# A change to a kernel

A Trainium2 kernel in raw Bass. Each change is traced through the code before it is run; then its result is given, and at the end why.

## The inputs

From the reference program:

~~~python
D_MODEL = 2048
BATCH = 1
SEQ = 256
DEPTH = 1
DEC_BATCH = 8
DEC_SEQ = 1
PAST_LEN = 2048
PAGE_SIZE = 128
HEAD_DIM = 64
ATT_W = D_MODEL // 4
RWKV_W = (3 * D_MODEL) // 8
CONV_W = D_MODEL - ATT_W - RWKV_W
ATT_HEADS = ATT_W // HEAD_DIM
RWKV_HEADS = RWKV_W // HEAD_DIM
W_LORA = 64
A_LORA = 64
G_LORA = 128
RWKV_PROJ = 3 * RWKV_W + W_LORA + A_LORA + G_LORA
MIX_PROJ = 3 * ATT_W + RWKV_PROJ + 3 * CONV_W
D_FF = ((8 * D_MODEL) // 3 + 255) // 256 * 256
CONV_K = 3
DILATION_GROUPS = ((128, 1), (512, 4), (2048, 16))
SWA_BUF = 2048
NORM_EPS = 1e-6
RWKV_GN_EPS = 64e-5
kernel_name = "hybrid_rwkv7_dilated_swa_shortconv_step"
~~~

The reference program's inputs, by name, type and shape:

~~~text
x_prompt: float32 [1, 256, 2048]
x_sample: float32 [8, 1, 2048]
cache_swa_k: float32 [1, 8, 2048, 8, 64]
cache_swa_v: float32 [1, 8, 2048, 8, 64]
state_wkv: float32 [1, 8, 12, 64, 64]
state_shift: float32 [1, 8, 2560]
state_conv: float32 [1, 8, 2, 768]
ffn1_norm: float32 [1, 2048]
ffn1_w_gate: float32 [1, 2048, 5632]
ffn1_w_up: float32 [1, 2048, 5632]
ffn1_w_down: float32 [1, 5632, 2048]
mix_norm: float32 [1, 2048]
w_in: float32 [1, 2048, 6400]
q_norm: float32 [1, 64]
k_norm: float32 [1, 64]
rwkv_mu: float32 [1, 2560]
rwkv_w0: float32 [1, 768]
rwkv_w2: float32 [1, 64, 768]
rwkv_a0: float32 [1, 768]
rwkv_a2: float32 [1, 64, 768]
rwkv_g2: float32 [1, 128, 768]
rwkv_k_k: float32 [1, 768]
rwkv_k_a: float32 [1, 768]
rwkv_r_k: float32 [1, 12, 64]
rwkv_ln_w: float32 [1, 768]
rwkv_ln_b: float32 [1, 768]
conv_w: float32 [1, 3, 768]
conv_b: float32 [1, 768]
w_out: float32 [1, 2048, 2048]
ffn2_norm: float32 [1, 2048]
ffn2_w_gate: float32 [1, 2048, 5632]
ffn2_w_up: float32 [1, 2048, 5632]
ffn2_w_down: float32 [1, 5632, 2048]
~~~

## The kernel

This version passes the check below. Parts that the changes do not touch are left out, as marked.

~~~python
from contextlib import ExitStack
import numpy as np
import concourse.bass as bass
from concourse import mybir
F32 = mybir.dt.float32
F32R = mybir.dt.float32r
U32 = mybir.dt.uint32
ACT = mybir.ActivationFunctionType
ALU = mybir.AluOpType
AX = mybir.AxisListType
P = 128
D = 2048
FF = 5632
MIX = 6400
T = 256
NB = 8
N = T + NB
KT = D // P
FT = FF // P
MT = MIX // P
CK = 4
CW = 2 * P
RING = 4
RW = 768
RT = RW // P
H = 12
C = 64
PAST = 2048
# ... lines 29 to 31 left out
DILATIONS = (1, 4, 16)
SPAN = 128
GU_PER, DN_PER, IN_PER, OUT_PER = 8, 12, 4, 4
GU1 = 0
DN1 = GU1 + GU_PER * FT // 2
IN = DN1 + DN_PER * KT // 2
OUT_K0 = (0, 12, 4, 8)
OUT = IN + IN_PER * MT // 2
# ... lines 40 to 47 left out
def tables():
# ... lines 49 to 52 left out
    mult = ((dist >= 0) & (dist <= SPAN)).astype(np.float32)
    for dil in DILATIONS[1:]:
# ... lines 55 to 57 left out
    blk = np.kron(np.eye(2), np.ones((C, C))).astype(np.float32)
# ... lines 59 to 68 left out
    for bj in range(32):
        for par in range(2):
            for g, dil in enumerate(DILATIONS):
                alibi[bj, par, g] = -slope(2 * (bj % 4) + par) * dil * (P - np.arange(P))
# ... lines 73 to 83 stand in the diff
    ctx = ExitStack()
    base = 16512
    placed = {}
    def at(name, shape, dt, off):
        placed[name] = off
        return nc.alloc_sbuf_tensor_at(name, shape, dt, offset=base + off)
# ... lines 90 to 93 left out
    M0 = 66048
# ... lines 95 to 98 left out
    E0 = M0 + 126720
# ... lines 100 to 110 left out
    ones = at("ones", [P, P], F32, K0 + 3680)
    eps = at("eps", [P, 4], F32, K0 + 4192)
    vrowb = at("vrowb", [68, P], F32, K0 + 4224)
    ident, blk = cb[:, 0:P], cb[:, P:2 * P]
    ep, gep = eps[:, 0:1], eps[:, 1:2]
# ... lines 116 to 121 left out
    mixH = at("mixH", [P, KT, N], F32R, M0)
    mixL = at("mixL", [P, KT, N], F32R, M0 + 16896)
    A0 = M0
    PB = M0 + 40128
    pj = at("pj", [P, MT, N], F32, PB)
# ... lines 127 to 130 left out
    zoT = at("zoT", [60, P], F32, E0 + 6144)
# ... lines 132 to 136 left out
    rq = at("rq", [P, 8, N], F32, A0 + 23552)
    qkr = at("qkr", [96, P], F32, A0 + 32000)
# ... lines 139 to 145 stand in the diff
    osm = at("osm", [P, 64], F32, A0 + 38144)
    sa = at("sa", [32, 2, 385], F32, E0 + 8448)
    calb = at("calb", [32, 768], F32, E0 + 11552)
    pex = at("pex", [32, 2, 64], F32, E0 + 5632)
    psf = at("psf", [P, 32], F32, E0 + 5504)
    shc = at("shc", [P, 180], F32, E0 + 4224)
# ... lines 152 to 157 left out
    cgat = at("cgat", [96, 50], F32, E0 + 3680)
    smal = at("smal", [96, 66], F32, E0 + 3936)
    G = RT * N * 4
    PR = PB + 12 * N * 4
    aT = at("aT", [P, RT, N], F32, PB)
    bT = at("bT", [P, RT, N], F32, PB + G)
    F0 = PB + 32 * N * 4
    gg = at("gg", [P, RT, N], F32, F0)
    bv = at("bv", [P, RT, N], F32, M0 + 33792)
# ... lines 167 to 170 left out
    kk = at("kk", [P, RT, N], F32, L0 + 3 * G)
    t1 = at("t1", [P, RT, N], F32, L0 + 4 * G)
    t2 = at("t2", [P, RT, N], F32, L0 + 5 * G)
# ... lines 174 to 179 stand in the diff
    sv = at("sv", [96, 6, C], F32, M0 + 5760)
    ycat = at("ycat", [96, 2, C], F32, M0 + 7296)
    cm = at("cm", [P, 16, C], F32, E0 + 8448)
# ... lines 183 to 196 left out
    ps = ctx.enter_context(nc.psum_tensor("ps", [P, 8, 512], F32))
    sems = {}
    def S(name):
        if name not in sems:
            sems[name] = ctx.enter_context(nc.semaphore(name))
        return sems[name]
    q_dram = nc.dram_tensor("q_rows", (4 * NB, P), F32, kind="Internal").ap()
    s_dram = nc.dram_tensor("wkv_rows", (6 * 48, P), F32, kind="Internal").ap()
# ... lines 205 to 216 left out
    def head(act, nk, first, per, i, k, fresh=False):
        act.wait_ge(S(f"landed{k % RING}"), i * (16 * (per // RING)) + 16 * (first // RING + k // RING + 1))
        if not fresh:
            act.wait_ge(S("chunk_used"), number(first, per, i, k) - RING + 1)
        nc.scalar.activation(wH[:, k % RING, 0:nk, :], raw[:, k % RING, 0:nk, :], ACT.Copy
                             ).then_inc(S("head_made"), 1)
    def tail(dve, nk, first, per, i, k):
        dve.wait_ge(S("head_made"), number(first, per, i, k) + 1)
        nc.vector.tensor_tensor(wL[:, k % RING, 0:nk, :], raw[:, k % RING, 0:nk, :],
                                wH[:, k % RING, 0:nk, :].bitcast(F32), ALU.subtract
                                ).then_inc(S("tail_made"), 1)
# ... lines 228 to 301 left out
        def step(i, fresh=False):
            for k in range(GU_PER):
                load(sp, views[name + ("_w_gate" if k < 4 else "_w_up")], CK * (k % 4), CK, i, gu, GU_PER, i, k,
                     fresh=fresh and k < RING)
        step(0, fresh=u == 0)
# ... lines 307 to 366 left out
    def act_in(act):
# ... lines 368 to 375 left out
        beside = {
# ... lines 377 to 380 left out
            14: [lambda: act_exp(act, 0), lambda: act_exp(act, 1)],
# ... lines 382 to 388 stand in the diff
                head(act, CK, IN, IN_PER, i, k)
            for part in beside.get(i, []):
# ... lines 391 to 555 left out
    def pe_in(pe):
# ... lines 557 to 566 left out
        beside = {
# ... lines 568 to 577 left out
# ... lines 578 to 586 stand in the diff
            for k in range(4):
                products(pe, xH, xL, CK * k, CK, 2 * (i % 2), k == 0, k == 3, IN, IN_PER, i, k)
# ... lines 589 to 680 left out
    def vec(name, j=0, n=1):
        return vcol[:, 1, VB[name] + j:VB[name] + j + n]
# ... lines 683 to 685 left out
    def link(ins, dve):
        chain[0] += 1
        ins.then_inc(S("vector_step"), 1)
        dve.wait_ge(S("vector_step"), chain[0])
    def linked(instrs, dve):
        for ins in instrs:
            chain[0] += 1
# ... lines 693 to 704 stand in the diff
# ... lines 705 to 711 left out
    def pe_shift(pe):
        pe.wait_ge(S("conv_state"), 2)
        pe.wait_ge(S("projected"), MT // 2 - 1)
        nc.tensor.transpose(ps[0:60, 3, 0:P], zo[:].rearrange("p c r -> p (c r)"), ident
                            ).then_inc(S("conv_turned"), 1)
# ... lines 717 to 727 stand in the diff
# ... lines 728 to 741 left out
    def dve_conv_taps(dve):
        for i in (2, 1, 0):
            back = 2 - i
            for j in range(RT):
# ... lines 746 to 748 left out
                else:
                    ins = nc.vector.scalar_tensor_tensor(out, src, vec("cw", 6 * i + j), out, ALU.mult, ALU.add)
# ... lines 751 to 753 left out
    def dve_conv_samples(dve):
# ... lines 755 to 758 left out
        link(v.tensor_tensor(smp, smp, ctmp[:], ALU.add), dve)
        link(v.tensor_tensor(ctmp[:], pc[:, :, T:N], spread(vec("cw", 12, 6), NB), ALU.mult), dve)
# ... lines 761 to 771 stand in the diff
                        ).then_inc(S("conv_split"), 1)
    pq, pk, pv = pj[:, 0:4], pj[:, 4:8], pj[:, 8:12]
# ... lines 774 to 835 left out
    def pe_turn_sample_probs(pe):
# ... lines 837 to 841 left out
        last.then_inc(S("sample_turned"), 1)
# ... lines 843 to 845 left out
# ... lines 846 to 856 stand in the diff
        act.wait_ge(S("projected"), 6)
        nc.scalar.activation(rq[:], pj[:, 0:8], ACT.Square).then_inc(S("qk_squared"), 1)
# ... lines 859 to 865 left out
    def act_exp(act, b):
        if b == 0:
            act.wait_ge(S("score_max"), 1)
        cols = slice(P, 384) if b else slice(0, P)
        for h in range(8):
            nc.scalar.activation(sc[:, h, cols], sc[:, h, cols], ACT.Exp, bias=am[:, 16 + b * 8 + h:17 + b * 8 + h],
                                 scale=0.125).then_inc(S("exp_made"), 1)
    def act_probs(act, g):
        for h in (4 * g + 1, 4 * g + 3):
            act.wait_ge(S("probs_turned"), h + 1)
            nc.scalar.activation(sc[:, h, :], ps[:, 4 + h % 4, 0:384], ACT.Copy).then_inc(S("probs_a"), 1)
# ... lines 877 to 882 stand in the diff
            nc.scalar.activation(sa[:, a, :], sa[:, a, :], ACT.Exp, bias=smal[0:32, 2 + a:3 + a]
                                 ).then_inc(S("sample_exp"), 1)
# ... lines 885 to 894 stand in the diff
        dve.wait_ge(S("vectors_b_set"), 1)
    def dve_norm(dve, g):
# ... lines 897 to 900 left out
        v.scalar_tensor_tensor(x, x, vec("kn" if g else "qn"), r, ALU.mult, ALU.mult).then_inc(S("qk_normed"), 1)
# ... lines 902 to 907 left out
    def dve_sample_rows(dve):
        dve.wait_ge(S("qkv_turned"), 1)
# ... lines 910 to 916 stand in the diff
                                           ALU.mult, ALU.add).then_inc(S("scores_read"), 1)
# ... lines 918 to 926 left out
        cols = slice(P, 384) if b else slice(0, P)
        dve.wait_ge(S("exp_made"), 8 * b + 8)
        mult = catt[:, 384:768][:, cols].unsqueeze(1).broadcast_to([P, 8, w])
# ... lines 930 to 938 left out
    def dve_key_scores(dve, seqs):
        for b in seqs:
            dve.wait_ge(S("key_products"), b + 1)
            nc.vector.tensor_reduce(ss[:, :, :, b, :].rearrange("p g a j -> p g j a"),
                                    kb[b % 3][:].rearrange("p g (j a e) -> p g j a e", e=C, a=2), AX.X, ALU.add
                                    ).then_inc(S("key_scores"), 1)
        if seqs[-1] == NB - 1:
            dve.wait_ge(S("key_scores"), NB)
# ... lines 947 to 953 stand in the diff
        link(v.tensor_reduce(smal[0:32, 0:2], sa[:], AX.X, ALU.max), dve)
# ... lines 955 to 970 left out
    def dve_split_attention(dve):
        v = nc.vector
        dve.wait_ge(S("values_used"), NB)
        osf, oo = osm[:, 0:32], osm[:, 32:64]
        link(v.tensor_tensor(osf.rearrange("p (b j) -> p j b", b=NB),
                             ps[:, 5, 0:32].rearrange("p (b j) -> p j b", b=NB), pv[:, :, T:N], ALU.mult), dve)
        for a in range(2):
# ... lines 978 to 992 stand in the diff
        pool.dma_start(crow[:], t["state_conv"][0].rearrange("b i (r c) -> (b i r) c", c=P)).then_inc(S("rows_in"), 16)
        pool.dma_start(srow[:], t["state_shift"][0].rearrange("b (r c) -> (b r) c", c=P
                                                              ).rearrange("(h q) c -> q h c", h=2)
# ... lines 996 to 1020 stand in the diff
            pool.wait_ge(S(f"keys_in{b % 3}"), 48 * (b // 3 + 1))
            pool.wait_ge(S(f"queries_in{b % 2}"), 16 * (b // 2 + 1))
            q = qb[:, b % 2, :].unsqueeze(1).broadcast_to([P, 3, 512])
            nc.gpsimd.tensor_tensor(kb[b % 3][:], kb[b % 3][:], q, ALU.mult).then_inc(S("key_products"), 1)
            if b + 2 < NB:
                pool.wait_ge(S("key_products"), b + 1)
# ... lines 1027 to 1033 stand in the diff
        for n, r in ((7, 32), (8, 64)):
            for j in range(4):
# ... lines 1036 to 1061 stand in the diff
                pool.wait_ge(S("decayed"), 4)
# ... lines 1063 to 1069 stand in the diff
            return ap.unsqueeze(2).broadcast_to([96, C, C])
        g, steps = nc.gpsimd, [0]
        def step(ins):
            steps[0] += 1
            ins.then_inc(S("pool_step"), 1)
            pool.wait_ge(S("pool_step"), steps[0])
# ... lines 1076 to 1087 left out
        g.tensor_tensor(S1[:], S1[:], S2[:], ALU.add).then_inc(S("sample_state"), 1)
        pool.wait_ge(S("sample_state"), 1)
        pool.dma_start(o[9][0].rearrange("b h v k -> (b h) v k"), S1[:]).then_inc(S("sample_state_out"), 16)
        step(g.tensor_tensor(S2[:], S1[:], key(4), ALU.mult))
        key_sum(smal[:, 0:C])
        for a in range(2):
# ... lines 1094 to 1111 stand in the diff
            elif m < 12:
# ... lines 1113 to 1127 stand in the diff
                                       svec[:, 2 * q:2 * q + 2, :].rearrange("p a m -> p (a m)"), ident)
        last.then_inc(S("vectors_turned"), 1)
    def act_gates(act):
# ... lines 1131 to 1141 stand in the diff
                ins = nc.scalar.activation(aa[:, j, :], src, ACT.Sigmoid, bias=vec("a0", j))
# ... lines 1143 to 1152 stand in the diff
        ex(aT[:, :, 0:T], aT[:, :, 0:T], ACT.Exp, scale=-DECAY).then_inc(S("decays"), 1)
        ex(t1[:, :, 0:T], lc[:, :, 0:T], ACT.Exp, scale=DECAY).then_inc(S("decays"), 1)
# ... lines 1155 to 1157 left out
        ex(lc[:, :, 0:T], lc[:, :, 0:T], ACT.Exp, scale=-DECAY).then_inc(S("decays"), 1)
        act.wait_ge(S("vectors_turned"), 1)
        nc.scalar.activation(sT[:].rearrange("p q c -> p (q c)"), ps[0:96, 6, 0:384], ACT.Copy
# ... lines 1161 to 1167 stand in the diff
            v.tensor_tensor(dif[:, :, 1:T], px[:, :, 0:T - 1], px[:, :, 1:T], ALU.subtract),
# ... lines 1169 to 1192 stand in the diff
        for j in range(RT):
# ... lines 1194 to 1203 left out
        for q, src in ((2, bT[:, :, T:N]), (3, pkr[:, :, T:N]), (4, pr[:, :, T:N]), (5, pvr[:, :, T:N])):
# ... lines 1205 to 1238 left out
    def pe_chunks(pe):
        pe.wait_ge(S("decayed"), 4)
        pe.wait_ge(S("vectors_staged"), 1)
        for blk2 in range(2):
# ... lines 1243 to 1262 left out
            grams(3, bT, pr)
# ... lines 1264 to 1269 stand in the diff
                    if n:
# ... lines 1271 to 1280 left out
                if n < 4:
                    for b in range(2):
                        pe.wait_ge(S("level_qbd_out"), 2 * (8 * blk2 + 2 * n + b + 1))
                        for h in heads(b):
# ... lines 1285 to 1296 stand in the diff
                        last = nc.tensor.matmul(spot(3 if cp else 0, h)[R, :], Aak[R, pos(h), :],
                                                tok[R, 0, h * C:h * C + C], start=True, stop=True)
                last.then_inc(S("chunk_av"), 1)
            for cp in range(2):
# ... lines 1301 to 1320 left out
                if n:
# ... lines 1322 to 1324 left out
                                                pr[feat(h), h // 2, c], start=True, stop=True)
# ... lines 1326 to 1332 stand in the diff
                for b in range(2):
# ... lines 1334 to 1344 left out
                    last = nc.tensor.matmul(out, tok[R, 0, d], Ark[R, pos(h), :], start=False, stop=True)
# ... lines 1346 to 1357 stand in the diff
        w = cols.stop - cols.start
# ... lines 1359 to 1375 stand in the diff
        cols, _ = GROUP[part]
# ... lines 1377 to 1396 stand in the diff
        nc.scalar.activation(mixH[:, 4:10, cols], pvr[:, :, cols], ACT.Copy).then_inc(S("rwkv_head"), 1)
    def dve_rwkv_tail(dve, part):
        cols, _ = GROUP[part]
        dve.wait_ge(S("rwkv_head"), part + 1)
        nc.vector.tensor_tensor(mixL[:, 4:10, cols], pvr[:, :, cols], mixH[:, 4:10, cols].bitcast(F32), ALU.subtract
                                ).then_inc(S("rwkv_split"), 1)
    def act_chunks(act):
# ... lines 1404 to 1412 left out
        for blk2 in range(2):
            act.wait_ge(S("tokens_turned"), blk2 + 1)
# ... lines 1415 to 1417 left out
            blocks(Xbd, Xc, ("x_level", 10 * blk2 + 1))
# ... lines 1419 to 1441 stand in the diff
            if blk2 == 0:
# ... lines 1443 to 1455 left out
            for n in range(5):
# ... lines 1457 to 1463 left out
                if n < 4:
# ... lines 1465 to 1472 stand in the diff
                    R = slice(cp * C, cp * C + C)
                    v.tensor_copy(half(Fc, b)[R], bank(r, b)[R]).then_inc(S("chunk_av_out"), 1)
            for cp in range(2):
                n = 2 * blk2 + cp
                R = slice(cp * C, cp * C + C)
                if n:
                    for b in range(2):
                        dve.wait_ge(S("chunk_as"), 2 * n - 1 + b)
                        dve.wait_ge(S("chunk_av_out"), 4 * blk2 + 2 * b + 2)
                        v.tensor_tensor(half(Fc, b)[R], bank(0, b)[R], half(Fc, b)[R], ALU.add
                                        ).then_inc(S("chunk_f_out"), 1)
                for b in range(2):
                    dve.wait_ge(S("chunk_u"), 2 * n + b + 1)
# ... lines 1486 to 1496 stand in the diff
# ... lines 1497 to 1508 left out
        dve.wait_ge(S("sample_turned_y"), 1)
        v.tensor_copy(pvr[:, :, T:N].rearrange("p j b -> p b j"),
# ... lines 1511 to 1518 stand in the diff
# ... lines 1519 to 1528 left out
    def _(sp):
# ... lines 1530 to 1535 left out
    def _(act):
# ... lines 1537 to 1544 stand in the diff
    @block.vector
    def _(dve):
        dve_start(dve)
# ... lines 1548 to 1555 stand in the diff
    @block.tensor
    def _(pe):
# ... lines 1558 to 1605 left out
~~~

## The check

Each version is built for the chip and then run in the instruction-level simulator with its race detector on. The run must end, and the outputs must be finite and agree with the reference within bounds. A version can fail by a data race, a semaphore race, a deadlock, NaN or inf, wrong values, a read of memory that it has not written, or a refusal by the build. The simulator fills memory that was never written with NaN and refuses most reads of bytes that still belong to an earlier tile.

## Change 1, to the kernel above

~~~diff
--- before.py
+++ after.py
@@ -73,11 +73,14 @@
     rows = np.arange(96)
     gather = (rows[:, None] // 2 == np.arange(48)[None, :]).astype(np.float32)
     parity = (rows[:, None] % 2 == np.arange(2)[None, :]).astype(np.float32)
+    heads = np.zeros((P, 22), np.float32)
+    heads[0:C, 10] = heads[C:P, 11] = 1
     return {
         "c_base": np.concatenate([ident, blk], 1),
         "c_att": np.concatenate([dist, mult], 1),
         "c_masks": masks,
         "c_alibi": alibi.reshape(32, 768),
+        "c_heads": heads, "c_spread": np.kron(np.eye(12), np.ones((1, C))).astype(np.float32),
         "c_gather": np.concatenate([gather, parity], 1),
     }
 def build(nc, t, o):
@@ -139,7 +142,7 @@
     kb = [at("kb0", [P, 3, 512], F32, A0 + 23552),
           at("kb1", [P, 3, 512], F32, PB + 32 * N * 4 - 12288),
           at("kb2", [P, 3, 512], F32, PB + 32 * N * 4 - 6144)]
-    vb = at("vb", [P, 2, 3, 512], F32, A0 + 11264)
+    vb = at("vb", [P, 3, 3, 512], F32, A0 + 11264)
     qb = at("qb", [P, 2, 512], F32, A0 + 32512)
     ss = at("ss", [P, 3, 2, NB, 4], F32, A0 + 36608)
     pS = at("pS", [P, 3, 2, 32], F32, A0 + 37376)
@@ -174,6 +177,9 @@
     lora = at("lora", [P, 2, RW], F32, M0 + 4224)
     dif = at("dif", [P, 20, N], F32, L0)
     rst = at("rst", [P, T], F32, E0 + 12544)
+    hd = at("hd", [P, 22], F32, E0 + 14624)
+    hs = at("hs", [H, RW], F32, M0 + 21120)
+    hn = at("hn", [H, N], F32, E0 + 13568)
     S1 = at("S1", [96, C, C], F32, 16384)
     S2 = at("S2", [96, C, C], F32, 32768)
     sT = at("sT", [96, 3, P], F32, M0 + 4224)
@@ -382,7 +388,10 @@
             17: [lambda: act_probs(act, 0)],
             18: [lambda: act_probs(act, 1)],
             19: [lambda: act_attended(act)],
+            20: [lambda: act_load_values(act, (0, 1, 2))],
             21: [lambda: act_sample_exp(act)],
+            23: [lambda: act_load_values(act, (3, 4, 5))],
+            24: [lambda: act_load_values(act, (6, 7))],
         }
         for i in range(3, MT // 2):
             for k in range(4):
@@ -578,9 +587,9 @@
             19: [lambda: pe_turn_key_scores(pe)],
             21: [lambda: pe_turn_sample_probs(pe)],
             20: [lambda: pe_turn_state_rows(pe)],
-            22: [lambda: pe_sample_values(pe, (0, 1))],
-            23: [lambda: pe_sample_values(pe, (2, 3, 4))],
-            24: [lambda: pe_sample_values(pe, (5, 6, 7))],
+            22: [lambda: pe_sample_values(pe, (0, 1, 2))],
+            23: [lambda: pe_sample_values(pe, (3, 4, 5))],
+            24: [lambda: pe_sample_values(pe, (6, 7))],
         }
         for i in range(3, MT // 2):
             pe.wait_ge(S("projected"), i - 1)
@@ -693,12 +702,12 @@
             ins.then_inc(S("vector_step"), 1)
         dve.wait_ge(S("vector_step"), chain[0])
     def pool_state_rows(pool):
-        pool.wait_ge(S("conv_rows"), 1)
+        pool.wait_ge(S("state_rows"), 1)
         pool.dma_start(o[6][0, 0].rearrange("i (r c) -> (i r) c", c=P), zoT[0:12, :]).then_inc(S("written"), 16)
         for b in range(NB):
             pool.dma_start(o[11][0, b, 1, :].rearrange("(r c) -> r c", c=P), zoT[12 + 6 * b:18 + 6 * b, :]
                            ).then_inc(S("written"), 16)
-        pool.wait_ge(S("state_rows"), 2)
+        pool.wait_ge(S("state_rows"), 3)
         pool.dma_start(o[5][0].rearrange("a (r c) -> (a r) c", c=P), so[0:20, 0, :]).then_inc(S("written"), 16)
         shift = o[10][0].rearrange("b (r c) -> (b r) c", c=P)
         pool.dma_start(shift[0:100, :], so[20:120, 0, :]).then_inc(S("written"), 16)
@@ -717,11 +726,12 @@
         pe.wait_ge(S("shift_columns"), 1)
         nc.tensor.transpose(ps[0:120, 6, 0:P], shc[:, 0:120], ident)
         nc.tensor.transpose(ps[0:60, 7, 0:P], shc[:, 120:180], ident).then_inc(S("shift_turned"), 1)
-    def act_shift(act):
+    def act_split_conv(act):
         act.wait_ge(S("conv_made"), 1)
         nc.scalar.activation(mixH[:, 10:16, :], pu, ACT.Copy).then_inc(S("conv_head"), 1)
+    def act_shift(act):
         act.wait_ge(S("conv_turned"), 1)
-        nc.scalar.activation(zoT[:], ps[0:60, 3, 0:P], ACT.Copy).then_inc(S("conv_rows"), 1)
+        nc.scalar.activation(zoT[:], ps[0:60, 3, 0:P], ACT.Copy).then_inc(S("state_rows"), 1)
         act.wait_ge(S("shift_turned"), 1)
         nc.scalar.activation(so[0:120, 0, :], ps[0:120, 6, 0:P], ACT.Copy).then_inc(S("state_rows"), 1)
         nc.scalar.activation(so[0:60, 1, :], ps[0:60, 7, 0:P], ACT.Copy).then_inc(S("state_rows"), 1)
@@ -761,11 +771,9 @@
         link(v.tensor_tensor(smp, smp, ctmp[:], ALU.add), dve)
         link(v.tensor_tensor(smp, smp, spread(vec("cb", 0, 6), NB), ALU.add), dve)
         v.tensor_tensor(pu, pu, pb, ALU.mult).then_inc(S("conv_made"), 1)
-    def dve_shift(dve):
+    def dve_split_conv(dve):
         v = nc.vector
-        dve.wait_ge(S("projected"), MT // 2)
-        v.tensor_copy(shc[:].rearrange("p (c r) -> p r c", r=20), pj[:, 12:32, T - 1:N]
-                      ).then_inc(S("shift_columns"), 1)
+        dve.wait_ge(S("sample_kv_out"), 16 * 8)
         dve.wait_ge(S("conv_head"), 1)
         dve.wait_ge(S("conv_made"), 1)
         v.tensor_tensor(mixL[:, 10:16, :], pu, mixH[:, 10:16, :].bitcast(F32), ALU.subtract
@@ -846,11 +854,11 @@
     def pe_sample_values(pe, seqs):
         pe.wait_ge(S("sample_columns"), 1)
         for b in seqs:
-            pe.wait_ge(S(f"values_in{b % 2}"), 48 * (b // 2 + 1))
+            pe.wait_ge(S(f"values_in{b % 3}"), 48 * (b // 3 + 1))
             for j in range(4):
                 m = 4 * b + j
                 for g in range(3):
-                    last = nc.tensor.matmul(ps[:, 4, 2 * m:2 * m + 2], vb[:, b % 2, g, j * P:j * P + P],
+                    last = nc.tensor.matmul(ps[:, 4, 2 * m:2 * m + 2], vb[:, b % 3, g, j * P:j * P + P],
                                             pS[:, g, :, m], start=g == 0, stop=g == 2)
             last.then_inc(S("values_used"), 1)
     def act_squares(act):
@@ -877,6 +885,22 @@
     def act_attended(act):
         act.wait_ge(S("attended"), 1)
         nc.scalar.activation(pq[:, :, 0:T], ps[:, 4:8, 0:T], ACT.Copy).then_inc(S("attend_out"), 1)
+    def cache_rows(engine, cache, b, dst, signal):
+        src = t[cache][0, b].rearrange("s h e -> s (h e)")
+        for g, dil in enumerate(DILATIONS):
+            if dil == 1:
+                keys = src[PAST - P:PAST, :]
+            else:
+                keys = src[PAST - dil * P:PAST, :].rearrange("(p d) f -> p d f", d=dil)[:, 0, :]
+            engine.dma_start(dst[:, g, :], keys).then_inc(S(signal), 16)
+    def act_load_values(act, seqs):
+        if seqs[0] == 0:
+            act.wait_ge(S("attended"), 1)
+            act.wait_ge(S("key_scores"), NB)
+        for b in seqs:
+            if b >= 3:
+                act.wait_ge(S("values_used"), b - 2)
+            cache_rows(act, "cache_swa_v", b, vb[:, b % 3], f"values_in{b % 3}")
     def act_sample_exp(act):
         act.wait_ge(S("sample_max"), 1)
         for a in range(2):
@@ -885,10 +909,10 @@
     def act_split_attention(act):
         act.wait_ge(S("values_used"), NB)
         act.wait_ge(S("prompt_kv_out"), 32)
-        nc.scalar.activation(mixH[:, 0:4, 0:T], pq[:, :, 0:T], ACT.Copy).then_inc(S("attend_head"), 1)
+        nc.scalar.activation(mixH[:, 0:4, 0:T], pq[:, :, 0:T], ACT.Copy).then_inc(S("attention_head"), 1)
         act.wait_ge(S("sample_out"), 2)
         nc.scalar.activation(mixH[:, 0:4, T:N], osm[:, 32:64].rearrange("p (b j) -> p j b", b=NB), ACT.Copy
-                             ).then_inc(S("sample_head"), 1)
+                             ).then_inc(S("attention_head"), 1)
     def dve_vectors(dve):
         dve.wait_ge(S("vectors_b_turned"), 1)
         nc.vector.tensor_copy(vcol[:, 1, :], ps[:, 4, 0:68]).then_inc(S("vectors_b_set"), 1)
@@ -910,7 +934,7 @@
         nc.vector.tensor_copy(qkr[:], ps[0:96, 4, 0:P]).then_inc(S("sample_rows"), 1)
     def dve_scores(dve, g):
         if g == 0:
-            dve.wait_ge(S("att_tables_in"), 16)
+            dve.wait_ge(S("att_tables_in"), 32)
         for h in range(4 * g, 4 * g + 4):
             dve.wait_ge(S("scores_made"), h + 1)
             nc.vector.scalar_tensor_tensor(sc[:, h, :], catt[:, 0:384], -8.0 * slope(h), ps[:, 4 + h % 4, 0:384],
@@ -947,7 +971,7 @@
     def dve_sample_max(dve):
         v = nc.vector
         dve.wait_ge(S("keys_turned"), 1)
-        dve.wait_ge(S("alibi_in"), 16)
+        dve.wait_ge(S("att_tables_in"), 32)
         linked([v.scalar_tensor_tensor(sa[:, :, 0:384], ps[0:32, 4:6, 0:384], 0.125,
                                        calb[:].rearrange("p (a k) -> p a k", a=2), ALU.mult, ALU.add),
                 v.tensor_scalar(sa[:, :, 384], ps[0:32, 6, 0:2], 0.125, None, ALU.mult)], dve)
@@ -978,15 +1002,15 @@
             f = slice(a * C, a * C + C)
             v.tensor_tensor(oo[f, :], ps[f, 4, 0:64].rearrange("p (m a) -> p m a", a=2)[:, :, a], osf[f, :], ALU.add
                             ).then_inc(S("sample_out"), 1)
-        dve.wait_ge(S("attend_head"), 1)
+        dve.wait_ge(S("attention_head"), 1)
         v.tensor_tensor(mixL[:, 0:4, 0:T], pq[:, :, 0:T], mixH[:, 0:4, 0:T].bitcast(F32), ALU.subtract
-                        ).then_inc(S("attend_split"), 1)
-        dve.wait_ge(S("sample_head"), 1)
+                        ).then_inc(S("attention_split"), 1)
+        dve.wait_ge(S("attention_head"), 2)
         dve.wait_ge(S("sample_out"), 2)
         v.tensor_tensor(mixL[:, 0:4, T:N], oo.rearrange("p (b j) -> p j b", b=NB),
-                        mixH[:, 0:4, T:N].bitcast(F32), ALU.subtract).then_inc(S("sample_split"), 1)
+                        mixH[:, 0:4, T:N].bitcast(F32), ALU.subtract).then_inc(S("attention_split"), 1)
     def pool_attention(pool):
-        pool.dma_start(cgat[:], t["c_gather"]).then_inc(S("gather_in"), 16)
+        pool.dma_start(cgat[:], t["c_gather"]).then_inc(S("rwkv_tables_in"), 16)
         pool.wait_ge(S("projected"), 1)
         pool.wait_ge(S("squares_added"), 16)
         pool.dma_start(catt[:], t["c_att"]).then_inc(S("att_tables_in"), 16)
@@ -996,25 +1020,17 @@
                        ).then_inc(S("rows_in"), 16)
         pool.dma_start(o[11][0, :, 0, :], t["state_conv"][0][:, 1, :]).then_inc(S("written"), 16)
         pool.wait_ge(S("norm_summed"), 2)
-        pool.dma_start(calb[:], t["c_alibi"]).then_inc(S("alibi_in"), 16)
+        pool.dma_start(calb[:], t["c_alibi"]).then_inc(S("att_tables_in"), 16)
         pool.wait_ge(S("sample_rows"), 1)
-        pool.dma_start(q_dram, qkr[0:32, :]).then_inc(S("queries_out"), 16)
-        def rows(cache, b, dst, s):
-            src = t[cache][0, b].rearrange("s h e -> s (h e)")
-            for g, dil in enumerate(DILATIONS):
-                if dil == 1:
-                    keys = src[PAST - P:PAST, :]
-                else:
-                    keys = src[PAST - dil * P:PAST, :].rearrange("(p d) f -> p d f", d=dil)[:, 0, :]
-                pool.dma_start(dst[:, g, :], keys).then_inc(S(s), 16)
+        pool.dma_start(q_dram, qkr[0:32, :]).then_inc(S("rows_out"), 16)
         def queries(b):
             pool.dma_start(qb[:, b % 2, :].rearrange("p (r c) -> p r c", c=P),
                            q_dram.rearrange("(r b) c -> b r c", b=NB)[b:b + 1].broadcast_to([P, 4, P])
                            ).then_inc(S(f"queries_in{b % 2}"), 16)
         pool.wait_ge(S("qk_normed"), 2)
         for b in range(3):
-            rows("cache_swa_k", b, kb[b], f"keys_in{b}")
-        pool.wait_ge(S("queries_out"), 16)
+            cache_rows(pool, "cache_swa_k", b, kb[b], f"keys_in{b}")
+        pool.wait_ge(S("rows_out"), 16)
         queries(0)
         queries(1)
         for b in range(NB):
@@ -1027,7 +1043,7 @@
                 queries(b + 2)
             if 1 <= b and b + 2 < NB:
                 pool.wait_ge(S("key_scores"), b)
-                rows("cache_swa_k", b + 2, kb[(b + 2) % 3], f"keys_in{(b + 2) % 3}")
+                cache_rows(pool, "cache_swa_k", b + 2, kb[(b + 2) % 3], f"keys_in{(b + 2) % 3}")
         for n, a in ((2, 0), (3, 2)):
             pool.dma_start(o[n][0, 0].rearrange("(b p) h e -> p b (h e)", p=P), kv[:, a:a + 2, :]
                            ).then_inc(S("prompt_kv_out"), 16)
@@ -1036,26 +1052,26 @@
                 pool.dma_start(o[n][0, :, 0, 2 * j:2 * j + 2, :].rearrange("b h e -> b (h e)"),
                                qkr[r + 8 * j:r + 8 * j + 8, :]).then_inc(S("sample_kv_out"), 16)
         pool.wait_ge(S("attended"), 1)
-        for b in range(NB):
-            if b >= 2:
-                pool.wait_ge(S("values_used"), b - 1)
-            rows("cache_swa_v", b, vb[:, b % 2], f"values_in{b % 2}")
         pool.wait_ge(S("sample_kv_out"), 16 * 8)
         pool.wait_ge(S("prompt_kv_out"), 32)
-        pool.wait_ge(S("sample_split"), 1)
-        pool.dma_start(lora[0:C, 0, :], t["rwkv_w2"][0]).then_inc(S("lora_in"), 16)
-        pool.dma_start(lora[C:P, 0, :], t["rwkv_a2"][0]).then_inc(S("lora_in"), 16)
-        pool.dma_start(lora[:, 1, :], t["rwkv_g2"][0]).then_inc(S("lora_in"), 16)
+        pool.dma_start(lora[0:C, 0, :], t["rwkv_w2"][0]).then_inc(S("rwkv_tables_in"), 16)
+        pool.dma_start(lora[C:P, 0, :], t["rwkv_a2"][0]).then_inc(S("rwkv_tables_in"), 16)
+        pool.dma_start(lora[:, 1, :], t["rwkv_g2"][0]).then_inc(S("rwkv_tables_in"), 16)
+        pool.wait_ge(S("sample_turned"), 1)
+        pool.wait_ge(S("self_probs"), 1)
+        pool.dma_start(hd[:], t["c_heads"]).then_inc(S("rwkv_tables_in"), 16)
+        pool.dma_start(cm[:], t["c_masks"].rearrange("p (m c) -> p m c", c=C)).then_inc(S("rwkv_tables_in"), 16)
+        pool.wait_ge(S("values_used"), NB)
+        pool.dma_start(hs[:], t["c_spread"]).then_inc(S("rwkv_tables_in"), 16)
         pool.wait_ge(S("chunk_used"), OUT)
         pool.dma_start(S1[:], t["state_wkv"][0].rearrange("b h v k -> (b h) v k")).then_inc(S("state_in"), 16)
-        pool.dma_start(cm[:], t["c_masks"].rearrange("p (m c) -> p m c", c=C)).then_inc(S("masks_in"), 16)
     pr, pkr, pvr = pj[:, 12:18], pj[:, 18:24], pj[:, 24:30]
     px = pj[:, 12:32]
     pf = ps[:].rearrange("p b c -> p (b c)")
     def pool_rwkv(pool):
         pool.wait_ge(S("vectors_staged"), 1)
-        pool.dma_start(s_dram.rearrange("(t p) c -> p t c", p=96), sT[:]).then_inc(S("vectors_out"), 16)
-        pool.wait_ge(S("vectors_out"), 16)
+        pool.dma_start(s_dram.rearrange("(t p) c -> p t c", p=96), sT[:]).then_inc(S("rows_out"), 16)
+        pool.wait_ge(S("rows_out"), 32)
         pool.dma_start(sv[:], s_dram.rearrange("(q m) (a e) -> (m a) q e", q=6, a=2)).then_inc(S("vectors_back"), 16)
         for m in (Abd, Xbd, Qbd):
             if m is Abd:
@@ -1063,7 +1079,7 @@
             nc.gpsimd.memset(m[:], 0.0).then_inc(S("blocks_cleared"), 1)
         pool.wait_ge(S("vectors_back"), 16)
         pool.wait_ge(S("state_in"), 16)
-        pool.wait_ge(S("gather_in"), 16)
+        pool.wait_ge(S("rwkv_tables_in"), 112)
         def key(q):
             return sv[:, q, :].unsqueeze(1).broadcast_to([96, C, C])
         def val(ap):
@@ -1094,18 +1110,39 @@
             g.tensor_scalar(ycat[:, a, :], smal[:, 0:C], cgat[:, 48 + a:49 + a], None, ALU.mult
                             ).then_inc(S("sample_y"), 1)
         pool.wait_ge(S("sample_state_out"), 16)
+        def steps_done(instrs):
+            for ins in instrs:
+                steps[0] += 1
+                ins.then_inc(S("pool_step"), 1)
+            pool.wait_ge(S("pool_step"), steps[0])
+        group_gate(pool, g, 0, steps_done)
         pool.wait_ge(S("final_state"), 1)
         for a in range(2):
             pool.dma_start(o[4][0, 0].rearrange("(j a) v k -> a v j k", a=2)[a], wkT[:, :, a * C:a * C + C]
                            ).then_inc(S("written"), 16)
         pool.wait_ge(S("written"), 16 * (5 + NB + 2))
     def pe_gates(pe):
-        pe.wait_ge(S("lora_in"), 48)
+        pe.wait_ge(S("rwkv_tables_in"), 112)
+        pe.wait_ge(S("head_terms"), 1)
+        pe.wait_ge(S("projected"), MT // 2)
+        for j in range(RT):
+            last = nc.tensor.matmul(ps[0:H, 0, 0:N], hd[:, 10 - 2 * j:22 - 2 * j], t2[:, j, :],
+                                    start=j == 0, stop=j == RT - 1)
+        last.then_inc(S("head_sums"), 1)
+        pe.wait_ge(S("state_rows"), 3)
+        pe.wait_ge(S("rwkv_tables_in"), 112)
         pe.wait_ge(S("lora_bent"), 2)
         for m in range(18):
             j = m % 6
-            if m >= 8:
-                pe.wait_ge(S("gates_out"), m - 7)
+            if m >= 2:
+                pe.wait_ge(S("gates_out"), m - 1)
+            if m == 6:
+                pe.wait_ge(S("head_scale"), 1)
+                pe.wait_ge(S("sample_out"), 2)
+                pe.wait_ge(S("state_rows"), 1)
+                for i in range(RT):
+                    last = nc.tensor.matmul(ps[:, i, 0:N], hs[:, i * P:i * P + P], hn[:], start=True, stop=True)
+                last.then_inc(S("head_spread"), 1)
             cols = slice(j * P, j * P + P)
             if m < 6:
                 a, b = lora[0:C, 0, cols], pj[0:C, 30, :]
@@ -1113,15 +1150,13 @@
                 a, b = lora[C:P, 0, cols], pj[C:P, 30, :]
             else:
                 a, b = lora[:, 1, cols], pj[:, 31, :]
-            nc.tensor.matmul(ps[:, m % 8, 0:N], a, b, start=True, stop=True).then_inc(S("gates_made"), 1)
+            nc.tensor.matmul(ps[:, 6 + m % 2, 0:N], a, b, start=True, stop=True).then_inc(S("gates_made"), 1)
         pe.wait_ge(S("gates_out"), 18)
-        for n, src in ((1, t2), (2, t2)):
-            pe.wait_ge(S("head_terms"), n)
-            if n == 2:
-                pe.wait_ge(S("kk_root"), 1)
-            for j in range(RT):
-                last = nc.tensor.matmul(ps[:, j, 0:N], blk, src[:, j, :], start=True, stop=True)
-            last.then_inc(S("head_sums"), 1)
+        pe.wait_ge(S("head_terms"), 2)
+        pe.wait_ge(S("kk_made"), 1)
+        for j in range(RT):
+            last = nc.tensor.matmul(ps[:, j, 0:N], blk, t2[:, j, :], start=True, stop=True)
+        last.then_inc(S("head_sums"), 1)
         pe.wait_ge(S("sample_vectors"), 6)
         for q in range(3):
             last = nc.tensor.transpose(ps[0:96, 6, q * P:q * P + P],
@@ -1131,11 +1166,19 @@
         act.wait_ge(S("mixed"), 2)
         nc.scalar.activation(pj[0:C, 30, :], pj[0:C, 30, :], ACT.Tanh).then_inc(S("lora_bent"), 1)
         nc.scalar.activation(pj[:, 31, :], pj[:, 31, :], ACT.Sigmoid).then_inc(S("lora_bent"), 1)
+        act.wait_ge(S("kk_raw"), 6)
+        nc.scalar.activation(t2[:], t1[:], ACT.Square).then_inc(S("head_terms"), 1)
+        act_split_attention(act)
+        act_split_conv(act)
+        act_shift(act)
+        act.wait_ge(S("head_sums"), 1)
+        nc.scalar.activation(hn[:], ps[0:H, 0, 0:N], ACT.Sqrt).then_inc(S("head_root"), 1)
         act.wait_ge(S("mixed"), 20)
+        act.wait_ge(S("conv_split"), 1)
         for m in range(18):
             j = m % 6
             act.wait_ge(S("gates_made"), m + 1)
-            src = ps[:, m % 8, 0:N]
+            src = ps[:, 6 + m % 2, 0:N]
             if m < 6:
                 ins = nc.scalar.activation(sw[:, j, :], src, ACT.Sigmoid, bias=vec("w0", j))
             elif m < 12:
@@ -1143,10 +1186,6 @@
             else:
                 ins = nc.scalar.activation(gg[:, j, :], src, ACT.Copy)
             ins.then_inc(S("gates_out"), 1)
-        act.wait_ge(S("kk_raw"), 6)
-        nc.scalar.activation(t2[:], t1[:], ACT.Square).then_inc(S("head_terms"), 1)
-        act.wait_ge(S("head_sums"), 1)
-        nc.scalar.activation(t2[:], ps[:, 0:RT, 0:N], ACT.Sqrt).then_inc(S("kk_root"), 1)
         act.wait_ge(S("decay_logs"), 7)
         act.wait_ge(S("kk_made"), 1)
         ex = nc.scalar.activation
@@ -1161,7 +1200,10 @@
                              ).then_inc(S("vectors_staged"), 1)
     def dve_gates(dve):
         v = nc.vector
-        dve.wait_ge(S("conv_split"), 1)
+        dve.wait_ge(S("projected"), MT // 2)
+        dve.wait_ge(S("conv_made"), 1)
+        v.tensor_copy(shc[:].rearrange("p (c r) -> p r c", r=20), pj[:, 12:32, T - 1:N]
+                      ).then_inc(S("shift_columns"), 1)
         dve.wait_ge(S("shift_columns"), 1)
         dve.wait_ge(S("conv_turned"), 1)
         linked([
@@ -1169,24 +1211,29 @@
             v.tensor_scalar(dif[:, :, 0:1], px[:, :, 0:1], -1.0, None, ALU.mult),
             v.tensor_tensor(dif[:, :, T:N], shT[:], px[:, :, T:N], ALU.subtract),
         ], dve)
-        for j in [18, 19] + list(range(18)):
+        for n, j in enumerate((18, 19, *range(6, 12), *range(6), *range(12, 18))):
+            if n == 8:
+                dve.wait_ge(S("mixed"), 8)
+                for i in range(RT):
+                    v.tensor_scalar(t1[:, i, :], pkr[:, i, :], vec("kk", i), None, ALU.mult).then_inc(S("kk_raw"), 1)
             v.scalar_tensor_tensor(px[:, j, :], dif[:, j, :], vcol[:, 0, VA["mu"] + j:VA["mu"] + j + 1],
                                    px[:, j, :], ALU.mult, ALU.add).then_inc(S("mixed"), 1)
         linked([v.memset(rst[:], 1.0)], dve)
         linked([v.memset(rst[:, 0:T:C], 0.0)], dve)
         dve.wait_ge(S("mixed"), 20)
-        for j in range(RT):
-            v.tensor_scalar(t1[:, j, :], pkr[:, j, :], vec("kk", j), None, ALU.mult).then_inc(S("kk_raw"), 1)
+        dve_split_attention(dve)
+        dve_split_conv(dve)
+        dve.wait_ge(S("head_root"), 1)
+        link(v.tensor_scalar(hn[:], hn[:], 1e-12, None, ALU.max), dve)
+        v.reciprocal(hn[:], hn[:]).then_inc(S("head_scale"), 1)
         dve.wait_ge(S("gates_out"), 6)
         for j in range(RT):
             v.tensor_tensor_scan(lc[:, j, 0:T], rst[:], sw[:, j, 0:T], 0.0, ALU.mult, ALU.add
                                  ).then_inc(S("decay_logs"), 1)
         dve.wait_ge(S("decay_logs"), 6)
         v.tensor_tensor(aT[:, :, 0:T], lc[:, :, 0:T], sw[:, :, 0:T], ALU.subtract).then_inc(S("decay_logs"), 1)
-        dve.wait_ge(S("kk_root"), 1)
-        link(v.tensor_scalar(t2[:], t2[:], 1e-12, None, ALU.max), dve)
-        link(v.reciprocal(t2[:], t2[:]), dve)
-        v.tensor_tensor(kk[:], t1[:], t2[:], ALU.mult).then_inc(S("kk_made"), 1)
+        dve.wait_ge(S("head_spread"), 1)
+        v.tensor_tensor(kk[:], t1[:], ps[:, 0:RT, 0:N], ALU.mult).then_inc(S("kk_made"), 1)
         dve.wait_ge(S("kk_made"), 1)
         dve.wait_ge(S("gates_out"), 12)
         instrs = [v.tensor_tensor(bT[:], kk[:], aa[:], ALU.mult)]
@@ -1264,6 +1311,8 @@
             pe.wait_ge(S("grams_out"), 6 * blk2 + 1)
             grams(0, pkr, pr)
             pe.wait_ge(S("grams_out"), 6 * blk2 + 6)
+            if blk2:
+                pe_group_sums(pe, 0)
             for n, lv in enumerate(LEVELS):
                 m = 10 * blk2 + 2 * n
                 for b in range(2):
@@ -1285,12 +1334,14 @@
                             last = nc.tensor.matmul(spot(2, h), Qbd[:, pos(h), :], Xc[:, pos(h), :],
                                                     start=True, stop=True)
                         last.then_inc(S("level_x"), 1)
-                if blk2 and n in (0, 2):
-                    pe_group_sums(pe, 0, n // 2)
+                if blk2 and n == 1:
+                    pe_group_squares(pe, 0)
+                if blk2 and n == 3:
+                    pe_group_spread(pe, 0)
             for b in range(2):
                 pe.wait_ge(S("z_level"), 10 * blk2 + 9 + b)
                 if blk2:
-                    pe.wait_ge(S("group_read"), 1)
+                    pe.wait_ge(S("group_scaled"), 1)
                 for h in heads(b):
                     for cp in range(2):
                         R = slice(cp * C, cp * C + C)
@@ -1326,7 +1377,7 @@
                     last.then_inc(S("chunk_rs"), 1)
                 if n == 3:
                     pe.wait_ge(S("sample_y"), 2)
-                    pe.wait_ge(S("gather_in"), 16)
+                    pe.wait_ge(S("rwkv_tables_in"), 112)
                     pe.wait_ge(S("chunk_av_out"), 8)
                     nc.tensor.matmul(ps[:, 7, 0:48], ycat[:].rearrange("p a e -> p (a e)"), cgat[:, 0:48],
                                      start=True, stop=True).then_inc(S("sample_turned_y"), 1)
@@ -1346,12 +1397,13 @@
                 last.then_inc(S("chunk_o"), 1)
         pe.wait_ge(S("chunk_y"), 7)
         pe.wait_ge(S("sample_y_placed"), 1)
-        pe_group_sums(pe, 1, 0)
+        pe_group_sums(pe, 1)
         pe.wait_ge(S("chunk_state"), 4)
         for j in range(RT):
             last = nc.tensor.transpose(pf[0:C, 3072 + j * P:3072 + j * P + P], ST[:, j, :], ident)
         last.then_inc(S("state_turned"), 1)
-        pe_group_sums(pe, 1, 1)
+        pe_group_squares(pe, 1)
+        pe_group_spread(pe, 1)
     GROUP = ((slice(0, P), 6), (slice(P, N), 0))
     def group_bank(part):
         cols, b = GROUP[part]
@@ -1359,17 +1411,28 @@
         return ps[:, b:b + 2, 0:3 * w].rearrange("p b (j c) -> p b j c", c=w)
     def tiles(m, cols):
         return m[:, :, cols].rearrange("p (b j) c -> p b j c", b=2)
-    def pe_group_sums(pe, part, square):
+    def pe_group_sums(pe, part):
         cols, _ = GROUP[part]
-        if square:
-            pe.wait_ge(S("group_squares"), part + 1)
         for j in range(RT):
-            last = nc.tensor.matmul(group_bank(part)[:, j // 3, j % 3, :], blk, (bT if square else pvr)[:, j, cols],
+            last = nc.tensor.matmul(group_bank(part)[:, j // 3, j % 3, :], blk, pvr[:, j, cols], start=True, stop=True)
+        last.then_inc(S("group_sums"), 1)
+    def pe_group_squares(pe, part):
+        cols, b = GROUP[part]
+        pe.wait_ge(S("group_squares"), part + 1)
+        for j in range(RT):
+            last = nc.tensor.matmul(ps[0:H, b, 0:cols.stop - cols.start], hd[:, 10 - 2 * j:22 - 2 * j], bT[:, j, cols],
+                                    start=j == 0, stop=j == RT - 1)
+        last.then_inc(S("group_squared"), 1)
+    def pe_group_spread(pe, part):
+        cols, _ = GROUP[part]
+        pe.wait_ge(S("head_scale"), part + 2)
+        for j in range(RT):
+            last = nc.tensor.matmul(group_bank(part)[:, j // 3, j % 3, :], hs[:, j * P:j * P + P], hn[:, cols],
                                     start=True, stop=True)
-        last.then_inc(S("group_sums"), 1)
+        last.then_inc(S("head_spread"), 1)
     def dve_group_centre(dve, part):
         cols, _ = GROUP[part]
-        dve.wait_ge(S("group_sums"), 2 * part + 1)
+        dve.wait_ge(S("group_sums"), part + 1)
         nc.vector.scalar_tensor_tensor(tiles(pvr, cols), group_bank(part), -1.0 / C, tiles(pvr, cols),
                                        ALU.mult, ALU.add).then_inc(S("group_centred"), 1)
     def act_group_squares(act, part):
@@ -1377,20 +1440,27 @@
         act.wait_ge(S("group_centred"), part + 1)
         nc.scalar.activation(bT[:, :, cols], pvr[:, :, cols], ACT.Square).then_inc(S("group_squares"), 1)
     def act_group_root(act, part):
+        cols, b = GROUP[part]
+        act.wait_ge(S("group_squared"), part + 1)
+        nc.scalar.activation(hn[:, cols], ps[0:H, b, 0:cols.stop - cols.start], ACT.Sqrt, bias=eps[0:H, 1:2],
+                             scale=1.0 / C).then_inc(S("head_root"), 1)
+    def dve_group_scale(dve, part):
         cols, _ = GROUP[part]
-        act.wait_ge(S("group_sums"), 2 * part + 2)
-        nc.scalar.activation(tiles(bT, cols), group_bank(part), ACT.Sqrt, bias=gep, scale=1.0 / C
-                             ).then_inc(S("group_read"), 1)
-    def dve_group_norm(dve, part):
+        dve.wait_ge(S("head_root"), part + 2)
+        nc.vector.reciprocal(hn[:, cols], hn[:, cols]).then_inc(S("head_scale"), 1)
+    def dve_group_scaled(dve, part):
         cols, _ = GROUP[part]
-        v, y, r = nc.vector, pvr[:, :, cols], bT[:, :, cols]
-        dve.wait_ge(S("group_read"), part + 1)
-        link(v.reciprocal(r, r), dve)
-        link(v.tensor_tensor(y, y, r, ALU.mult), dve)
-        linked([v.tensor_scalar(y[:, j, :], y[:, j, :], vec("lnw", j), vec("lnb", j), ALU.mult, ALU.add)
-                for j in range(RT)], dve)
-        link(v.tensor_tensor(y, y, bv[:, :, cols], ALU.add), dve)
-        v.tensor_tensor(y, y, gg[:, :, cols], ALU.mult).then_inc(S("rwkv_made"), 1)
+        dve.wait_ge(S("head_spread"), part + 2)
+        nc.vector.tensor_tensor(tiles(pvr, cols), tiles(pvr, cols), group_bank(part), ALU.mult
+                                ).then_inc(S("group_scaled"), 1)
+    def group_gate(engine, side, part, step):
+        cols, _ = GROUP[part]
+        y = pvr[:, :, cols]
+        engine.wait_ge(S("group_scaled"), part + 1)
+        step([side.tensor_scalar(y[:, j, :], y[:, j, :], vec("lnw", j), vec("lnb", j), ALU.mult, ALU.add)
+              for j in range(RT)])
+        step([side.tensor_tensor(y, y, bv[:, :, cols], ALU.add)])
+        side.tensor_tensor(y, y, gg[:, :, cols], ALU.mult).then_inc(S("rwkv_made"), 1)
     def act_rwkv_head(act, part):
         cols, _ = GROUP[part]
         act.wait_ge(S("rwkv_made"), part + 1)
@@ -1419,23 +1489,24 @@
             for n in range(4):
                 blocks(Qbd, Qc, ("level_q_out", 10 * blk2 + 2 * n + 1))
                 blocks(Xbd, Xc, ("x_level", 10 * blk2 + 2 * n + 3))
+                if blk2 and n == 0:
+                    act_group_squares(act, 0)
+                    act.wait_ge(S("sample_state_out"), 16)
+                    act.wait_ge(S("sample_y"), 2)
                 if blk2 and n == 1:
-                    act_group_squares(act, 0)
-                if blk2 and n == 3:
                     act_group_root(act, 0)
-        act.wait_ge(S("sample_state_out"), 16)
-        act.wait_ge(S("sample_y"), 2)
-        for k in range(4):
-            head(act, CK, OUT, OUT_PER, 0, k)
+                if blk2:
+                    head(act, CK, OUT, OUT_PER, 0, n)
+        act.wait_ge(S("sample_turned_y"), 1)
+        act_rwkv_head(act, 0)
         act_group_squares(act, 1)
         act_group_root(act, 1)
         act.wait_ge(S("state_turned"), 1)
         cp(wkT[:].rearrange("p j c -> p (j c)"), pf[0:C, 3072:3072 + RW], ACT.Copy).then_inc(S("final_state"), 1)
-        act_rwkv_head(act, 0)
         act_rwkv_head(act, 1)
     def dve_chunks(dve):
         v = nc.vector
-        dve.wait_ge(S("masks_in"), 16)
+        dve.wait_ge(S("rwkv_tables_in"), 112)
         for blk2 in range(2):
             g = 5 * blk2
             i64 = cm[:, 0, :].unsqueeze(1).broadcast_to([P, H, C])
@@ -1465,8 +1536,14 @@
                     for b in range(2):
                         dve.wait_ge(S("level_x"), 8 * blk2 + 2 * n + b + 1)
                         v.copy_predicated(half(Xc, b), half_mask(7 + 2 * n, True), bank(2, b)).then_inc(S("x_level"), 1)
-                if blk2 and n == 1:
+                if blk2 and n == 0:
                     dve_group_centre(dve, 0)
+                if blk2 and n >= 1:
+                    tail(dve, CK, OUT, OUT_PER, 0, n - 1)
+                if blk2 and n == 2:
+                    dve_group_scale(dve, 0)
+                if blk2 and n == 4:
+                    dve_group_scaled(dve, 0)
             for b in range(2):
                 dve.wait_ge(S("chunk_av"), 2 * blk2 + b + 1)
                 for cp, r in ((0, 0), (1, 3)):
@@ -1486,11 +1563,6 @@
                     v.tensor_copy(half(Uc, b)[R], bank(1, b)[R]).then_inc(S("chunk_u_out"), 1)
                 s5 = ps[:, 5, 0:384].rearrange("p (j c) -> p j c", c=C)
                 w = spread(wc[:, :, n], C)
-                if n == 2:
-                    dve_group_norm(dve, 0)
-                    dve.wait_ge(S("sample_y"), 2)
-                    for k in range(4):
-                        tail(dve, CK, OUT, OUT_PER, 0, k)
                 dve.wait_ge(S("chunk_s"), n + 1)
                 if n == 0:
                     v.tensor_tensor(ST[:], s5, w, ALU.mult).then_inc(S("chunk_state"), 1)
@@ -1511,8 +1583,11 @@
                       ps[:, 7, 0:48].rearrange("p (b j) -> p b j", b=NB)).then_inc(S("sample_y_placed"), 1)
         dve.wait_ge(S("chunk_y"), 7)
         dve_group_centre(dve, 1)
+        dve_group_scale(dve, 1)
+        dve_group_scaled(dve, 1)
+        dve.wait_ge(S("group_scaled"), 2)
         dve_rwkv_tail(dve, 0)
-        dve_group_norm(dve, 1)
+        group_gate(dve, v, 1, lambda instrs: linked(instrs, dve))
         dve_rwkv_tail(dve, 1)
     def act_rwkv(act):
         act_gates(act)
@@ -1537,8 +1612,6 @@
         act_start(act)
         act_ffn(act, *FFN[0][:3])
         act_in(act)
-        act_split_attention(act)
-        act_shift(act)
         act_rwkv(act)
         act_out(act)
         act_ffn(act, *FFN[1][:3])
@@ -1548,8 +1621,6 @@
         dve_ffn(dve, *FFN[0][:3])
         dve_in(dve)
         project(dve, MT // 2 - 1, 0)
-        dve_split_attention(dve)
-        dve_shift(dve)
         dve_rwkv(dve)
         dve_out(dve)
         dve_ffn(dve, *FFN[1][:3])
~~~

### Trace

1. Hunks in order.
- tables: `c_heads` [128,22], `c_spread` [12,768].
- `vb` grows from 2 to 3 slots.
- New tiles: `hd` at E0+14624, `hs` at M0+21120, `hn` at E0+13568.
- ACT side jobs 20, 23, 24 load values; PE jobs 22–24 are regrouped.
- `state_rows` absorbs `conv_rows`; `act_split_conv`/`dve_split_conv` are split out; `values_in{b%3}`.
- Merged semaphores: `attention_head`, `attention_split`, `att_tables_in`, `rows_out`, `rwkv_tables_in`.
- Gates use PSUM banks 6–7; head sums go to bank 0; the spread goes to banks 0–5.
- Attention and conv splits move into the gates functions.
- Group norm becomes sums, squares, root, scale, spread, scaled; part 0's gate runs on Pool; OUT's first heads and tails move into the level loop.

2. `vb` space. A slot is 3·512·4 = 6144 B, so three end at A0+29696. Slot 2 is A0+23552..29696, exactly `kb0`, and lies inside `rq`. Does a load hit live keys? `act.wait_ge(S("key_scores"), NB)` covers all eight key reductions, and `S("attended")` precedes the first load. Slot 2's former tenants are finished.

3. Value loop. b=0,1,2 load without reuse. b=3 waits `values_used` 1 and overwrites slot 0; b=5 waits 3; b=7 waits 5, the use of b=4 in slot 1. PE waits 48 for b=0..2, 96 for 3..5, 144 for 6 and 7. Only one load of three DMAs is in flight per semaphore, since a reload follows the use that awaited the previous total. ACT job 23 needs uses from PE job 22; ACT job 24 needs uses 4 and 5 from PE job 23. Each lies a step back, so no cycle appears.

4. Merged DMA semaphores. `rwkv_tables_in` gets gather 1, lora 3, `hd` 1, `cm` 1, `hs` 1: 7·16 = 112, the number in every wait. `att_tables_in` gets two, waited at 32. `rows_out` waits 16 before the second DMA exists, then 32. The Trainium skill warns that two DMAs sharing a semaphore can fill each other's partial counts; here every wait is on the full outstanding total. `dve_scores` now needs the alibi load, which follows `norm_summed` 2, a product of squares and not of scores.

5. New tables' bytes. `hn` is 1056 B, E0+13568..14624; `rst` ends at 13568. `calb` spans 11552..14624 and was read by `dve_sample_max`, before `sample_exp`. `hd` starts where `calb` ends. `cm` at 8448..12544 covers `sa`; its load waits `sample_turned` and `self_probs`. `hs` is 3072 B at M0+21120, i.e. from `mixL` tile 4 to 24192, below tile 10 at 27456; it covers `vb`, and its load waits `values_used` NB. `hd` ends at 16512+66048+126720+14712 = 223992, below 229376.

6. The dropped Pool wait on `sample_split` before `lora` (M0+4224..10368). `vb` begins at 11264, and `act_split_attention` writes only M0..4224 of `mixH`. The kept `attended` and `prompt_kv_out` waits cover the attention side as far as printed; the exact placement of `kv`, `catt` and `sc` is left out.

7. Head selection. `hd[:, 10-2j:22-2j]` puts hot columns 10 and 11 at output rows 2j and 2j+1; j=5 gives 0:12. The [12,264] output accumulates in bank 0 with `start=j == 0`. `hs` and `hn` contract over 12 partitions to 128 rows. All are legal shapes.

8. Gates order. DVE mixes 18, 19, 6..11, then waits `mixed` 8 and forms `t1` from `pkr` (px 6..11, all mixed). ACT squares after `kk_raw` 6, then runs attention split, conv split and shift, then awaits `head_sums` 1. PE forms that sum after tables, `head_terms` 1 and `projected` 25, before waiting `state_rows` 3. In the attention split ACT raises `attention_head` 1, DVE raises `sample_out` 2 and then awaits it, ACT awaits `sample_out` 2 and raises 2. No cross wait.

9. Gate banks. m=0,1 use 6 and 7 after `state_rows` 3 (ACT's reads of them). m=2 waits `gates_out` 1; m=17 waits 16. At m=6, banks 0–5 need: bank 0 read by the root (via `head_scale`), bank 3 by `zoT` (`state_rows` 1), 4–5 by attention (`sample_out` 2). DVE reaches `head_scale` after `conv_head` and `head_root`, both issued by ACT before the gates loop, so m=6 is reachable. `kk_made` then guards the next sums.

10. Removing `conv_split` from the front of `dve_gates`: could `dif`, `t1` or `t2` overwrite `pu`? L0 and `pu` are left out. `gg` at F0 covers pj 32..37, and ACT waits `conv_split` before any gate write. That guards `gg`, `sw` and `aa`; for `dif` the printed lines decide nothing.

11. `osm` (A0+38144) lies in `bv` (M0+33792..40128). `bv` is made after `dve_split_attention`, which awaits `attention_head` 2, ACT's read. `mixL` 10:16 covers `qkr`; `sample_kv_out` 128 is awaited.

12. Level loop, block 1. PE sums first in banks 6–7; DVE centres at n=0; ACT squares at n=0; PE squares after n=1; ACT root at n=1; DVE scale at n=2 (`head_root` 2); PE spread after n=3 (`head_scale` 2); DVE applies at n=4. Every partner is at the same or an earlier level. Chunk products into bank pair 3 wait `group_scaled` 1. `pe_group_sums` has no own wait for `pvr`; it now follows `grams_out` 12, whose producer is left out.

13. Heads and tails moved early. `wH` writes cover `S1`. ACT first waits `sample_state_out` 16 and `sample_y` 2, and each tail waits `head_made`, so `S2` is free as well. Tails at n=1..4 take k=0..3, as heads at n=0..3. Pool's sample work does not depend on these levels.

14. Pool gate. Operands are SBUF only. `steps_done` waits each dependent batch, meeting the skill's rule that consecutive Pool instructions do not order the Q7 cores. It writes columns 0..127 while DVE works later columns. `rwkv_made` has two producers: DVE's second increment follows `dve_rwkv_tail(0)`, which needs `rwkv_head` 1, hence Pool's increment. No ambiguity.

15. Tail. ACT writes `mixH` 4:10 over `ycat` after `sample_turned_y`. `dve_rwkv_tail(0)` overwrites `hs` after `group_scaled` 2, hence after the last spread. Part 1's waits read `group_sums` 2, `group_squared` 2, `head_root` 3, `head_scale` 3, `head_spread` 3, matching the increments.

16. Weighing. No printed line yields a failure. The riskiest new access is `hs` inside the old value slots and later under `mixL`; `pool.wait_ge(S("values_used"), NB)` and `dve.wait_ge(S("group_scaled"), 2)` close both ends. Unseen placements (step 10) and unseen readers of renamed semaphores keep some doubt. The forecast is a pass.

Verdict before the run: it passes the check (chance of passing: 71 in 100).

### Result

The version passed the check.

## Why change 1 passed

A near version failed with a data race:

~~~text
RaceCondition: Single-core race (core 0)
READ(ycat_132) without proper synchronization with prior op WRITE(mixH_76) which is Activation instruction #641, but this READ is only synchronized with Activation instructions through #640.
Prior Instruction I-1692 : ACT Activation wait:S[rwkv_made]>=1 out=[dt.float32r@mixH_76_set+1056:[[4224, 128], [264, 6], [1, 128]]] in=[dt.float32@pj_78_set+6336:[[13200, 128], [264, 6], [1, 128]], 0, 1, 0] func=ActivationFunctionType.Copy  update:S[rwkv_head]++1
[cut]
~~~

From that version to this one:

~~~diff
--- before.py
+++ after.py
@@ -1433,5 +1433,5 @@
     def dve_group_centre(dve, part):
         cols, _ = GROUP[part]
-        dve.wait_ge(S("group_sums"), 2 * part + 1)
+        dve.wait_ge(S("group_sums"), part + 1)
         nc.vector.scalar_tensor_tensor(tiles(pvr, cols), group_bank(part), -1.0 / C, tiles(pvr, cols),
                                        ALU.mult, ALU.add).then_inc(S("group_centred"), 1)
@@ -1498,4 +1498,5 @@
                 if blk2:
                     head(act, CK, OUT, OUT_PER, 0, n)
+        act.wait_ge(S("sample_turned_y"), 1)
         act_rwkv_head(act, 0)
         act_group_squares(act, 1)
~~~

The easiest place to break is the early `act_rwkv_head(act, 0)`. It writes `mixH[:, 4:10, cols]`, inside M0+4224..10560. `ycat` sits at M0+7296..7808, and the PE reads it in the `sample_turned_y` matmul only at n == 3. `rwkv_made` 1 now comes from Pool's gate, which follows Pool's own `ycat` writes but does not wait for that PE read.

`act.wait_ge(S("sample_turned_y"), 1)` makes ACT wait for the matmul that consumed `ycat`. That matmul waits for `sample_y` 2, `chunk_av_out` 8 and tables at 112, none raised by ACT's later work, so the printed lines show no cycle.

The near version lacked this line. It also still awaited `group_sums` 3 for part 1, a count that two `pe_group_sums` calls never reach; the first hunk mends that separate fault, which the message does not report. The message names the pair: I-1692, Activation #641, waiting only `rwkv_made`>=1, writes `mixH` at +1056 (4·264, tile 4), and the `ycat` read is synchronized only through #640. The overwritten bytes could be what the PE multiplies.

Before change 1 the same head followed `act.wait_ge(S("state_turned"), 1)`. The PE issues that transpose after the `ycat` matmul, and the Trainium skill says matmuls complete in program order.

The deciding rule, that a tile's bytes may be overwritten by another engine only once their last reader is known complete, comes from the message and the code.

The trace in hindsight. The forecast was right. Step 15 decided it: "ACT writes `mixH` 4:10 over `ycat` after `sample_turned_y`" names the pair and its guard, though step 16 ranked `hs` as the riskier access. The recounts hold: 7·16 = 112, `hs` at M0+21120..24192, the end of `hd` at 223992, and part 1's waits of 2, 2, 3, 3, 3. Steps 6, 10 and 12 admit left-out placements or producers. Step 13's "`wH` writes cover `S1`" also rests on a placement not printed. The pass settles the doubts of steps 10 and 16 for the simulator; no chip run is shown.

To carry over. When a write is moved earlier onto bytes shared with another tile, list the waits it used to follow and check that the last reader of the old tile, here a matmul on another engine, is still awaited.
